# Transformer layer: banded and dilated attention, gated mixing, top-4 expert feed-forward

A Trainium2 kernel in raw Bass, and a series of changes to it. Each change is traced through the code, then its result is given.

The kernel projects 256 tokens with split high and low matmul operands, runs eight A heads and twelve B heads of attention as 16 units, gates and mixes the results, and then applies 32 experts before a last normalisation. Each engine has its own instruction queue, and hand-placed semaphores order them. In the attention loop the Tensor engine writes scores into `ps` banks 2 to 5, the Vector engine takes row maxima into `stat`, the Scalar engine exponentiates, and the Vector engine divides. Expert weights arrive as six pieces per expert through the nine slots of `ring`, which reuse memory of earlier stages: `attn`, `work`, `v_tok`, `wg`, `wu`, `wd` and the area at `xn_at`. The sync queue loads a piece once a semaphore shows that the slot's earlier readers are finished, and in the steady state that semaphore is `pieces_used`.

## The kernel

This version passes the check below. Parts that the changes do not touch are left out, as marked.

~~~python
from contextlib import ExitStack
import concourse.bass as bass
from concourse import mybir
P = 128
D = 1024
KT = D // P
SEQ = 256
NB = SEQ // P
HD = 64
HEADS_A = 8
HEADS_G = 4
DILATIONS = (1, 4, 16)
BAND = 128
NG = len(DILATIONS)
WIDTH_A = HEADS_A * HD
WIDTH_B = NG * HEADS_G * HD
QKV = 3 * WIDTH_A + 3 * WIDTH_B
ROT = 16
SCALE = HD ** -0.5
EPS = 1e-5
E = 32
TOP_K = 4
SLOTS = 64
MAX_OVER = SEQ * TOP_K // (SLOTS + 1)
PIECES = 6
RING = 9
RUN = 4
PARTS = 4
LIMIT = 7.0
ALPHA = 1.702
FAR = 4096.0
HIDE = -1.0e30
F32 = mybir.dt.float32
F32R = mybir.dt.float32r
I32 = mybir.dt.int32
U32 = mybir.dt.uint32
ALU = mybir.AluOpType
ACT = mybir.ActivationFunctionType
AX = mybir.AxisListType
CHUNK = 512
QK_CHUNKS = {0: 0, 1: 4, 3: 8, 4: 12, 5: 16}
V_CHUNKS = {2: (0, 512), 6: (512, 512), 7: (1024, 256)}
GATE_CHUNK0 = 8
N_CHUNKS = 12
CHUNK_COL = [0, 512, 1024, 1536, 2048, 2560, 3072, 3584, 3840, 4352, 4864, 5376]
QA, KA, QB, KB = 0, 4, 8, 14
C_ID, C_TRI, C_ONE, C_IOTA, C_EID, C_COS, C_SIN, C_PAIR = 0, 128, 256, 384, 448, 449, 481, 513
N_CONST = 577
MASK_A = [(0, 128), (128, 256)]
MASK_B = [(384, 384), (768, 768)]
N_MASK = 1536
# ... lines 52 to 78 left out
def layer(nc, x, ln_mix_g, w_in, b_gate_a, b_gate_b, w_o_a, w_o_b, w_out, ln_ffn_g, w_router, b_router,
          w_gate, b_gate, w_up, b_up, w_down, b_down, ln_final_g, consts, masks, out):
    ctx = ExitStack()
    def sb(name, shape, dt=F32):
        return ctx.enter_context(nc.sbuf_tensor(name, shape, dt))
    def sem(name):
        return ctx.enter_context(nc.semaphore(name))
    with ctx:
# ... lines 87 to 104 left out
        o_hi, o_lo = [t[:].rearrange("p b k t -> p (b k t)").rearrange("p (k t) -> p k t", t=SEQ) for t in (h_hi, h_lo)]
        attn = sb("attn", [P, 20 * SEQ + N_MASK])
        qk_t = attn[:, 0:20 * SEQ].rearrange("p (k t) -> p k t", t=SEQ)
        msk = attn[:, 20 * SEQ:20 * SEQ + N_MASK]
        mix_t = qk_t[:, 0:8, :]
        gates_at = nc.sbuf_base + (-nc.sbuf_base) % 32
        gates = sb("gates", [P, 2, KT, SEQ])
        o_t = sb("o_t", [P, 6, SEQ])
        work_at = nc.sbuf_base + (-nc.sbuf_base) % 32
        work_at = nc.sbuf_base + (-nc.sbuf_base) % 32
        work = sb("work", [P, 4608])
        v_tok = sb("v_tok", [P, NB, 1280])
        slot_wv = nc.alloc_sbuf_tensor_at("slot_wv", [P, RUN, D], F32, offset=work_at + 2560 * 4)
        slot_xh = nc.alloc_sbuf_tensor_at("slot_xh", [P, RUN, D], F32, offset=xn_at)
        stage = [work[:, 0:512], work[:, 512:1024]]
        rot_a = work[:, 1024:1152]
        rot_b = work[:, 1152:1280]
        probs = [work[:, 0:768], work[:, 768:1536]]
        masked = [work[:, 1536:2304], work[:, 2304:3072]]
        p_t = [work[:, 3072:3840], work[:, 3840:4608]]
        cst = sb("cst", [P, N_CONST])
        rows = sb("rows", [24, P])
        rows_f = sb("rows_f", [2, RUN * P])
        cols = sb("cols", [P, 32])
        bias_at = nc.sbuf_base + (-nc.sbuf_base) % 32
        bias_raw = sb("bias_raw", [P, 2, 512])
        bias_tab = nc.alloc_sbuf_tensor_at("bias_tab", [P, 2, 512], F32R, offset=bias_at)
        b_dn = [v_tok[0:E, 1, 768:1280], msk[0:E, D:D + 512]]
        w_rt = sb("w_rt", [P, KT, E])
        b_rt = sb("b_rt", [P, E])
        g_fin = attn[:, 0:D]
        y_out = wg[:, 0:NB, :]
        stat = sb("stat", [P, 64])
        ring = [attn[:, 8 * SEQ:24 * SEQ].rearrange("p (k c) -> p k c", c=D), slot_wv]
        ring += [t[:, 4 * j:4 * j + 4, :] for t in (wg, wu, wd) for j in range(2)] + [slot_xh]
        def every_fourth(ap, r):
            return ap[:, :].rearrange("p (c r) -> p r c", r=RUN)[:, r, :]
        def tile2k(g, k):
            return gates[:, g, k:k + 2, :].rearrange("p a t -> p (a t)")
        x_rows, g_act, sig, u_act, a_rows = tile2k(0, 0), tile2k(0, 2), tile2k(0, 4), tile2k(0, 6), tile2k(1, 0)
        x_g = tile2k(1, 2).rearrange("p (k c) -> p k c", c=SLOTS)
        y_bufs = [gates[:, 1, 4:8, :].rearrange("p a t -> p (a t)"), attn[:, D:2 * D]]
        a_t = o_t[:, 0:2, :].rearrange("p a t -> p (a t)").rearrange("p (k c) -> p k c", c=SLOTS)
        sel_t = o_t[:, 2, :]
        sel = work[:, 0:128].rearrange("p (b c) -> p b c", c=SLOTS)
        pick_bias = nc.alloc_sbuf_tensor_at("pick_bias", [P, 2 * SLOTS], F32R, offset=work_at + 128 * 4)
        bias_hi = nc.alloc_sbuf_tensor_at("bias_hi", [P, 2, 512], F32R, offset=gates_at)
        sel_p = work[:, 1536:1792].rearrange("p (b c) -> p b c", c=2 * SLOTS)
        iota_o = work[:, 256:320]
        pick = [work[:, at:at + 128].rearrange("p (k e) -> p k e", e=E) for at in (384, 512)]
        pick_p = work[:, 640:768].rearrange("p (k e) -> p k e", e=E)
# ... lines 156 to 167 left out
        ps = ctx.enter_context(nc.psum_tensor("ps", [P, 8, 512], F32))
        G, U, X, DN, Y = 0, 1, 2, 3, 4
        PROJ = ((0, 1), (4, 5))
        MIX = (0, 1, 6, 7)
# ... lines 172 to 226 left out
        N_UNITS = len(units)
        def unit_rows(u):
            kind, h, b = units[u]
            if kind == "a":
                return [(0, 0, 128, MASK_A[0][0]), (1, 128, 256, MASK_A[1][0])]
            return [(b, 0, MASK_B[b][1], MASK_B[b][0])]
# ... lines 233 to 240 left out
        def unit_out(u):
            kind, h, b = units[u]
            return (h // 2 if kind == "a" else 4 + h // 2), h % 2
        def width(u):
            return len(unit_blocks(u)) * P
        def parts_after(u):
            return [(GATE_CHUNK0 + 1 + u // 4, q) for q in ((0,), (1,), (2, 3), ())[u % 4]]
# ... lines 248 to 251 left out
        def _(sp):
            sp.dma_start(xs[:, 0, :], x_v[0]).then_inc(ld_x[0], 16)
            def chunk(c):
                if c >= 4:
                    sp.wait_ge(proj_done, NB * (c - 3))
                n = V_CHUNKS[c][1] if c in V_CHUNKS else CHUNK
                sp.dma_start(slots[c % 4][:, :, 0:n], win_v[:, :, CHUNK_COL[c]:CHUNK_COL[c] + n])\
                  .then_inc(ld_chunk[c % 4], 16)
            def piece(n, e):
                m, j = n % PIECES // 2, n % 2
                sp.dma_start(ring[n % RING][:], expert_v[m][e, j]).then_inc(ld_ring[n % RING], 16)
            sp.dma_start(cst[:], consts).then_inc(ld_cst, 16)
            for q in range(PARTS):
# ... lines 265 to 268 left out
            for r in range(1, 3):
                sp.dma_start(rows[8 * r:8 * r + 8, :], row_v[r]).then_inc(ld_rows, 16)
            sp.dma_start(rows_f[:], ln_ffn_g[0].rearrange("(j c) -> j c", c=RUN * P)).then_inc(ld_rows, 16)
            chunk(4)
            sp.dma_start(msk, masks).then_inc(ld_msk, 16)
            for part in range(2):
                for h in range(2):
                    at = 2 * E * part + E * h
                    sp.dma_start(bias_raw[at:at + E, 0, :], b_gate[0][:, 512 * h:512 * h + 512]).then_inc(ld_bias, 16)
                    sp.dma_start(bias_raw[at:at + E, 1, :], b_up[0][:, 512 * h:512 * h + 512]).then_inc(ld_bias, 16)
            sp.dma_start(w_rt[:].rearrange("p (j r) e -> p j r e", r=RUN), w_router[0].rearrange("(j p r) e -> p j r e", p=P, r=RUN))\
              .then_inc(ld_small, 16)
            sp.dma_start(b_rt[:], b_router.broadcast_to([P, E])).then_inc(ld_small, 16)
            for c in range(5, N_CHUNKS):
                chunk(c)
            sp.wait_ge(gate_done, 8)
            sp.dma_start(woa, w_o_a[0].rearrange("(k p) n -> p k n", p=P)).then_inc(ld_wo, 16)
            sp.dma_start(wob, w_o_b[0].rearrange("(k p) n -> p k n", p=P)).then_inc(ld_wo, 16)
            for h in range(2):
                sp.wait_ge(gate_done, 12 + 4 * h)
                sp.dma_start(wo[:, 4 * h:4 * h + 4, :], w_out[0].rearrange("(k p) n -> p k n", p=P)[:, 4 * h:4 * h + 4, :])\
                  .then_inc(ld_wout, 16)
            sp.wait_ge(scored, N_UNITS)
            sp.wait_ge(row_max, n_soft[N_UNITS])
            piece(0, 0)
            sp.wait_ge(pv_done, N_UNITS // 2)
            piece(1, 0)
            for h in range(2):
                sp.dma_start(b_dn[h], b_down[0][:, 512 * h:512 * h + 512]).then_inc(ld_bdn, 16)
            sp.wait_ge(oproj_done, KT)
            for n in range(2, 6):
                piece(n, 0)
            for n in range(6, 8):
                sp.wait_ge(wo_used, 2 * (n - 5))
                piece(n, 1)
            sp.dma_start(g_fin, ln_final_g.rearrange("(a d) -> a d", a=1).broadcast_to([P, D])).then_inc(ld_gfin, 16)
            sp.wait_ge(logit_done, NB)
            piece(8, 1)
            for n in range(RING, E * PIECES):
                sp.wait_ge(pieces_used, n - RING + 1)
                piece(n, n // PIECES)
            sp.wait_ge(over_ready, 1)
            count = sp.value_load(over_i[0:1, 16:17], min_val=0, max_val=MAX_OVER)
            with sp.If(count > 0):
                with sp.Fori(0, count) as k:
                    e = sp.value_load(over_i[0:1, bass.ds(k, 1)], min_val=0, max_val=E - 1)
                    for q in range(PIECES):
                        sp.wait_ge(pieces_used, (k + E - 1) * PIECES + q + 1)
                        piece(E * PIECES + q, e)
            for b in range(NB):
                for h in range(2):
                    sp.wait_ge(fin_ready, 2 * b + h + 1)
                    sp.dma_start(out_v[b][:, 512 * h:512 * h + 512], y_out[:, b, 512 * h:512 * h + 512]).then_inc(stored, 16)
            sp.wait_ge(stored, 32 * NB)
        @block.gpsimd
        def _(pool):
            pool.memset(stat[:, 60:62], -0.5).then_inc(neg_half, 1)
            pool.wait_ge(neg_half, 1)
            for n in range(3 * NB):
                pool.wait_ge(var_ready, n + 1)
                pool.tensor_tensor(stat[:, 12 + n:13 + n], stat[:, 6 + n:7 + n], stat[:, 60:61], ALU.pow)\
                    .then_inc(rstd_ready, 1)
        @block.scalar
        def _(act):
            act.dma_start(rows[0:8, :], row_v[0]).then_inc(ld_mix, 16)
            def split_hi(c, q):
                n = V_CHUNKS[c][1] if c in V_CHUNKS else CHUNK
                act.activation(w_hi[:, c % 2, 2 * q:2 * q + 2, 0:n], slots[c % 4][:, 2 * q:2 * q + 2, 0:n], ACT.Copy)\
                   .then_inc(hi_ready, 1)
            def chunk_loaded(c):
                if c == N_CHUNKS:
                    act.wait_ge(ld_wo, 32)
                else:
                    act.wait_ge(ld_chunk[c % 4], 16 * (c // 4 + (c % 4 > 0)))
            def split_hi_chunk(c):
                chunk_loaded(c)
                for q in range(PARTS):
                    split_hi(c, q)
# ... lines 347 to 349 left out
            act.wait_ge(ld_x[1], 16)
            act.activation(work[:, 1024:2048], xs[:, 1, :], ACT.Square, accum_out=stat[:, 1:2]).then_inc(sq_act, 1)
            split_hi_chunk(1)
            qk_seen = 0
            for c in range(8):
                for b in range(NB):
                    act.wait_ge(proj_done, NB * c + b + 1)
                    if c in QK_CHUNKS:
                        if qk_seen >= 2:
                            act.wait_ge(qk_turned, qk_seen - 1)
                        act.activation(stage[b], ps[:, PROJ[c % 2][b], :], ACT.Copy).then_inc(proj_read, 1)
                        qk_seen += 1
                    else:
                        at, n = V_CHUNKS[c]
                        act.activation(v_tok[:, b, at:at + n], ps[:, PROJ[c % 2][b], 0:n], ACT.Copy).then_inc(proj_read, 1)
                if c + 2 <= GATE_CHUNK0:
                    split_hi_chunk(c + 2)
            def evac_gate(t):
                act.wait_ge(gate_done, t + 1)
                act.activation(gates[:, t // 8, t % 8, :], ps[:, t % 2, 0:SEQ], ACT.Identity,
                               bias=cols[:, 8 + t:9 + t]).then_inc(gate_read, 1)
            def exps(u):
                for n, (b, at, w, _m) in enumerate(unit_rows(u)):
                    s = n_soft[u] + n
                    act.wait_ge(row_max, s + 1)
                    act.activation(probs[u % 2][:, at:at + w], masked[u % 2][:, at:at + w], ACT.Exp,
                                   bias=stat[:, 20 + (s % 4):21 + (s % 4)], scale=SCALE,
                                   accum_out=stat[:, 24 + (s % 4):25 + (s % 4)]).then_inc(exp_done, 1)
            def evac_o(t):
                act.wait_ge(pv_done, tile_end[t] + 1)
                act.activation(o_t[:, t, :], ps[:, 6 + t % 2, 0:SEQ], ACT.Copy).then_inc(o_ready, 1)
            act.wait_ge(ld_bias, 16 * 8)
            act.activation(bias_hi[2 * E:P], bias_raw[2 * E:P], ACT.Copy).then_inc(bias_hi_ready, 1)
# ... lines 383 to 386 left out
            for u in range(N_UNITS):
# ... lines 388 to 391 left out
                for c, q in parts_after(u):
                    if q == 0:
                        chunk_loaded(c)
                        act.wait_ge(gate_done, 4 * (c - GATE_CHUNK0 - 1))
                    split_hi(c, q)
                while tiles_out < len(tile_end) and 2 * tile_end[tiles_out] + 2 <= u - 1:
                    evac_o(tiles_out)
                    tiles_out += 1
            def split_o(t0, t1):
                act.wait_ge(o_ready, t1)
                act.activation(o_hi[:, t0:t1, :], o_t[:, t0:t1, :], ACT.Copy).then_inc(o_hi_ready, 1)
# ... lines 403 to 415 left out
            def item_sigmoid(n):
                act.wait_ge(g_ready, n + 1)
                act.activation(sig, g_act, ACT.Sigmoid, scale=ALPHA).then_inc(sig_done, 1)
            def turned_selection(pairs, bank=DN):
                act.wait_ge(sel_turned, pairs)
                act.activation(sel_t, ps[:, bank, 0:SEQ], ACT.Copy).then_inc(sel_t_ready, 1)
            def gathered_out(n):
                act.wait_ge(gathered, n + 1)
                act.activation(x_rows, ps[:, X, :], ACT.Copy).then_inc(x_rows_ready, 1)
            def turned_activation(n):
                act.wait_ge(a_turned, n + 1)
                act.activation(a_t.rearrange("p (h j) c -> p j h c", h=2),
                               ps[:, G, :].rearrange("p (j h c) -> p j h c", h=2, c=SLOTS), ACT.Copy)\
                   .then_inc(a_t_ready, 1)
            def item_out(n, side, y_pair):
                act.wait_ge(pieces_used, n * PIECES + 6)
                for h in range(2):
                    act.activation(y_pair[SLOTS * side:SLOTS * side + SLOTS, 512 * h:512 * h + 512],
                                   ps[SLOTS * h:SLOTS * h + SLOTS, DN, :], ACT.Copy).then_inc(y_ready, 1)
# ... lines 435 to 470 left out
        def _(pe):
            def turn(out_ap, in_ap):
                n = in_ap.shape[0]
                return pe.transpose(out_ap, in_ap, ident[0:n, 0:n])
# ... lines 475 to 477 left out
            def turn_input(b):
                pe.wait_ge(xn_ready, b + 1)
                for h in range(2):
                    for k in range(4):
                        mm = turn(ps[:, 2 + 2 * b + h, P * k:P * k + P], xn[:, b, P * (4 * h + k):P * (4 * h + k) + P])
                    mm.then_inc(x_turned, 1)
            qk_turns = 0
            def turn_qk(c):
                nonlocal qk_turns
                for b in range(NB):
                    pe.wait_ge(rotated, qk_turns + 1)
                    if qk_turns >= 2:
                        pe.wait_ge(qk_ready, qk_turns - 1)
                    for k in range(4):
                        mm = turn(ps[:, 2 + b, P * k:P * k + P], stage[b][:, P * k:P * k + P])
                    mm.then_inc(qk_turned, 1)
                    qk_turns += 1
            def lo_by_hi(c, b, bank, n, last=False):
                pe.wait_ge(h_lo_ready, 2 * (b + 1))
                for k in range(KT):
                    mm = pe.matmul(ps[:, bank, 0:n], h_lo[:, b, k, :], w_hi[:, c % 2, k, 0:n],
                                   start=False, stop=(last and k == KT - 1))
                return mm
            def hi_by_lo(c, b, bank, n, last=False):
                for k in range(KT):
                    if k % 2 == 0:
                        pe.wait_ge(lo_ready, PARTS * c + k // 2 + 1)
                    mm = pe.matmul(ps[:, bank, 0:n], h_hi[:, b, k, :], w_lo[:, c % 4, k, 0:n],
                                   start=False, stop=(last and k == KT - 1))
                return mm
            for c in range(8):
# ... lines 509 to 516 left out
                for b in range(NB):
# ... lines 518 to 520 left out
                    if c >= 2:
                        pe.wait_ge(proj_read, NB * (c - 2) + b + 1)
                    for k in range(KT):
                        if k % 4 == 0:
                            pe.wait_ge(h_ready, 2 * b + k // 4 + 1)
                        if k % 2 == 0:
                            pe.wait_ge(hi_ready, PARTS * c + k // 2 + 1)
                        pe.matmul(ps[:, bank, 0:n], h_hi[:, b, k, :], w_hi[:, c % 2, k, 0:n], start=(k == 0), stop=False)
                    if b == 0:
                        lo_by_hi(c, b, bank, n)
                        if c == 0:
                            turn_input(1)
                        mm = hi_by_lo(c, b, bank, n, last=True)
                    else:
                        hi_by_lo(c, b, bank, n)
                        mm = lo_by_hi(c, b, bank, n, last=True)
                    mm.then_inc(proj_done, 1)
                if c >= 1 and (c - 1) in QK_CHUNKS:
                    turn_qk(c - 1)
            def scores(u):
                kind, h, b = units[u]
                base = 2 + 2 * (u % 2)
                if u >= 2:
                    pe.wait_ge(p_ready, u - 1)
                elif u == 1:
                    pe.wait_ge(proj_read, NB * 8)
                if kind == "a":
                    r = HD * (h % 2)
                    q, k = qk_t[r:r + HD, QA + h // 2, :], qk_t[r:r + HD, KA + h // 2, :]
                    pe.matmul(ps[:, base, 0:128], q[:, 0:128], k[:, 0:128], start=True, stop=True)
                    mm = pe.matmul(ps[:, base, 128:384], q[:, 128:256], k[:, 0:256], start=True, stop=True)
                else:
                    keys = P * (b + 1)
                    for g in range(NG):
                        hh = HEADS_G * g + h
                        r = HD * (hh % 2)
                        q, k = qk_t[r:r + HD, QB + hh // 2, :], qk_t[r:r + HD, KB + hh // 2, :]
                        at = g * keys
                        mm = pe.matmul(ps[:, base + at // 512, at % 512:at % 512 + keys], q[:, P * b:P * b + P],
                                       k[:, 0:keys], start=True, stop=True)
                mm.then_inc(scored, 1)
            def gate_tile(t):
                c = GATE_CHUNK0 + t // 4
                if t % 4 == 0:
                    pe.wait_ge(hi_ready, PARTS * (c + 1))
                    pe.wait_ge(lo_ready, PARTS * (c + 1))
                if t >= 2:
                    pe.wait_ge(gate_read, t - 1)
                elif t == 0:
                    pe.wait_ge(proj_read, NB * 7)
                cut = slice(P * (t % 4), P * (t % 4) + P)
                for k in range(KT):
                    pe.matmul(ps[:, t % 2, 0:SEQ], w_hi[:, c % 2, k, cut], h_hi[:, :, k, :], start=(k == 0), stop=False)
                    pe.matmul(ps[:, t % 2, 0:SEQ], w_hi[:, c % 2, k, cut], h_lo[:, :, k, :], start=False, stop=False)
                    mm = pe.matmul(ps[:, t % 2, 0:SEQ], w_lo[:, c % 4, k, cut], h_hi[:, :, k, :],
                                   start=False, stop=(k == KT - 1))
                mm.then_inc(gate_done, 1)
            def turn_probs(u):
                base = 2 + 2 * (u % 2)
                pe.wait_ge(probs_ready, n_soft[u + 1])
                for (_b, at, _k, _v, _f, _l) in unit_blocks(u):
                    mm = turn(ps[:, base + at // 512, at % 512:at % 512 + P], probs[u % 2][:, at:at + P])
                mm.then_inc(p_turned, 1)
            def weigh_values(q):
                t = unit_out(2 * q)[0]
                pe.wait_ge(p_ready, 2 * q + 2)
                if t >= 2:
                    pe.wait_ge(o_ready, t - 1)
                for n in range(len(unit_blocks(2 * q))):
                    for u in (2 * q, 2 * q + 1):
                        (b, at, kb, v, first, last) = unit_blocks(u)[n]
                        half = unit_out(u)[1]
                        mm = pe.matmul(ps[HD * half:HD * half + HD, 6 + t % 2, P * b:P * b + P],
                                       v_tok[:, kb, v:v + HD], p_t[u % 2][:, at:at + P], start=first, stop=last,
                                       skip_group_check=True)
                mm.then_inc(pv_done, 1)
            pe.wait_ge(qk_ready, 10)
            pe.wait_ge(cols_ready, 2)
            scores(0)
            for u in range(N_UNITS):
                gate_tile(u)
                if u + 1 < N_UNITS:
                    scores(u + 1)
                turn_probs(u)
                if u >= 2 and u % 2 == 0:
                    weigh_values(u // 2 - 1)
            weigh_values(N_UNITS // 2 - 1)
            def mixer_product(m, tiles, columns):
                for k in tiles:
                    pe.matmul(ps[:, MIX[m % 4], columns], wo_hi[:, k, P * m:P * m + P], o_hi[:, k, :],
                              start=(k == tiles[0]), stop=False)
                    pe.matmul(ps[:, MIX[m % 4], columns], wo_hi[:, k, P * m:P * m + P], o_lo[:, k, :], start=False, stop=False)
                    mm = pe.matmul(ps[:, MIX[m % 4], columns], wo_lo[:, k, P * m:P * m + P], o_hi[:, k, :],
                                   start=False, stop=(k == tiles[-1]))
                return mm
            def mixer_a(m):
                if m < 2:
                    pe.wait_ge(gate_read, 15 + m)
                elif m >= 4:
                    pe.wait_ge(mix_ready, m - 3)
                mixer_product(m, range(0, 4), slice(0, SEQ))
            pe.wait_ge(lo_ready, PARTS * (N_CHUNKS + 1))
            pe.wait_ge(o_lo_ready, 1)
            mixer_a(0)
            for m in range(KT):
# ... lines 626 to 629 left out
                if m == 0:
                    pe.wait_ge(lo_ready, PARTS * (N_CHUNKS + 1) + 2)
                    pe.wait_ge(o_lo_ready, 2)
                mixer_product(m, range(4, 6), slice(SEQ, 2 * SEQ)).then_inc(oproj_done, 1)
            pe.wait_ge(ld_wout, 32)
            def out_product(b, h, ks=range(KT)):
                for k in ks:
                    if b == 0 and h == 0:
                        pe.wait_ge(mix_ready, k + 1)
                    mm = pe.matmul(ps[:, 2 + 2 * b + h, :], mix_t[:, k, P * b:P * b + P],
                                   wo[:, k, 512 * h:512 * h + 512], start=(k == 0), stop=(k == KT - 1))
                    if (b, h) == (1, 1) and k % 2:
                        mm.then_inc(wo_used, 1)
                if k == KT - 1 and (b, h) != (1, 1):
                    mm.then_inc(wout_done, 1)
            def turn_residual(b, h):
                pe.wait_ge(res_ready, 2 * b + h + 1)
                if b == 1:
                    pe.wait_ge(h_ready, 4 + h + 1)
                for k in range(4):
                    mm = turn(ps[:, 6 + h, P * k:P * k + P], every_fourth(xs[:, b, 512 * h:512 * h + 512], k))
                mm.then_inc(x_turned, 1)
            def logits_of(b, ks=range(KT)):
                for k in ks:
                    if k % 4 == 0:
                        pe.wait_ge(h_ready, 4 + 2 * b + k // 4 + 1)
                    mm = pe.matmul(ps[:, b, 0:E], h_t[:, k, P * b:P * b + P], w_rt[:, k, :],
                                   start=(k == 0), stop=(k == KT - 1))
                if k == KT - 1:
                    mm.then_inc(logit_done, 1)
            out_product(0, 0)
            out_product(0, 1)
            out_product(1, 0)
            pe.wait_ge(ld_small, 16 * 2)
            pe.wait_ge(bias_hi_ready, 2)
            pe.wait_ge(bias_lo_ready, 1)
            turn_residual(0, 0)
            turn_residual(0, 1)
            out_product(1, 1, range(0, 4))
            turn_residual(1, 0)
            out_product(1, 1, range(4, KT))
            logits_of(0, range(0, 4))
            turn_residual(1, 1)
            logits_of(0, range(4, KT))
            logits_of(1)
            pe.wait_ge(chosen_ready, 1)
            pe.matmul(ps[:, X, 0:E], tri, chosen[:, 0, :], start=True, stop=True)
            pe.matmul(ps[:, X, E:2 * E], ones, chosen[:, 0, :], start=True, stop=False)
            pe.wait_ge(chosen_ready, 2)
            pe.matmul(ps[:, X, E:2 * E], tri, chosen[:, 1, :], start=False, stop=True).then_inc(pos_done, 1)
            for b in range(NB):
                mm = pe.matmul(ps[0:E, G, 0:1], chosen[:, b, :], ones[:, 0:1], start=(b == 0), stop=(b == NB - 1))
# ... lines 682 to 690 left out
            def turn_rows(bank, rows_ap):
                for j in range(4):
                    mm = turn(ps[:, bank, P * j:P * j + P], every_fourth(rows_ap, j))
                return mm
            def turn_gathered(n):
                pe.wait_ge(x_rows_ready, n + 1)
                turn_rows(X, x_rows).then_inc(xg_turned, 1)
            def turn_activation(n):
                pe.wait_ge(act_ready, n + 1)
                turn_rows(G, a_rows).then_inc(a_turned, 1)
            def product(m, e, bank, lhs, bias=True, again=None):
                if bias:
                    if m == 0:
# ... lines 704 to 707 left out
                for j in range(2):
                    n = (E if again is not None else e) * PIECES + 2 * m + j
                    pe.wait_ge(ld_ring[n % RING], (n // RING + 1 if again is None else again + (n // RING + 1)) * 16)
                    for r in range(RUN):
                        k = RUN * j + r
                        for h in range(2):
                            mm = pe.matmul(ps[SLOTS * h:SLOTS * h + SLOTS, bank, :], lhs[:, k, :],
                                           ring[n % RING][:, r, 512 * h:512 * h + 512],
                                           start=(k == 0 and not bias), stop=(k == KT - 1), skip_group_check=True)
                    mm.then_inc(pieces_used, 1)
            def down(n, again=None):
                product(2, n, DN, a_t, bias=False, again=again)
            def turn_selection(pairs, outputs, bank=DN):
                if bank == DN:
                    pe.wait_ge(y_ready, outputs)
                pe.wait_ge(selp_ready, pairs)
                for b in range(NB):
                    mm = turn(ps[:, bank, P * b:P * b + P], sel_p[:, b, :])
                mm.then_inc(sel_turned, 1)
# ... lines 727 to 741 left out
            pe.wait_ge(prob_t_ready, 1)
            pe.matmul(ps[0:E, DN, 0:1], tri[0:E, 0:E], tab[:, 32:33], start=True, stop=True).then_inc(ostart_done, 1)
            def pair(i, first=False, last=False):
                for side in range(2):
# ... lines 746 to 752 left out
                    if side == 0 and first:
                        pe.wait_ge(tab_ready, 1)
                        pe.matmul(ps[:, DN, 0:33], ones[0:E, :], tab[:, 0:33], start=True, stop=True).then_inc(tab_done, 1)
                    if not (last and side):
                        turn_gathered(n + 1)
# ... lines 758 to 794 left out
        def _(dve):
            def variance(n):
                dve.tensor_scalar(stat[:, 6 + n:7 + n], stat[:, n:n + 1], 1.0 / D, EPS, ALU.mult, ALU.add)\
                   .then_inc(var_ready, 1)
            def normalise(n, b):
                dve.wait_ge(rstd_ready, n + 1)
                dve.tensor_scalar(xn[:, b, :], xs[:, b, :], stat[:, 12 + n:13 + n], None, ALU.mult)\
                   .then_inc(xn_ready, 1)
# ... lines 803 to 811 left out
            def spread(col, n):
                return col.rearrange("p (k a) -> p k a", a=1).broadcast_to([P, n[0], n[1]])
# ... lines 814 to 825 left out
            def split_lo(c, q):
                n = V_CHUNKS[c][1] if c in V_CHUNKS else CHUNK
                dve.wait_ge(hi_ready, PARTS * c + q + 1)
                dve.tensor_tensor(w_lo[:, c % 4, 2 * q:2 * q + 2, 0:n], slots[c % 4][:, 2 * q:2 * q + 2, 0:n],
                                  w_hi[:, c % 2, 2 * q:2 * q + 2, 0:n], ALU.subtract).then_inc(lo_ready, 1)
            input_out(0)
            split_lo(0, 0)
# ... lines 833 to 850 left out
            for c in range(8):
                for q in range(PARTS):
                    split_lo(c + 1, q)
                if c == 7:
                    dve.wait_ge(rows_turned, 2)
                    dve.tensor_copy(cols[:, 0:24], ps[:, 7, 0:24])
                    dve.tensor_copy(cols[:, 24:32].rearrange("p (j r) -> p r j", r=RUN),
                                    ps[:, 7, 24:32].rearrange("p (r j) -> p r j", r=RUN)).then_inc(cols_ready, 1)
                if c in QK_CHUNKS:
                    for b in range(NB):
                        dve.wait_ge(proj_read, NB * c + b + 1)
                        s = stage[b].rearrange("p (h d) -> p h d", d=HD)
                        ra = rot_a.rearrange("p (h d) -> p h d", d=ROT)
# ... lines 864 to 866 left out
                        if steps:
                            dve.wait_ge(rotated, seen)
                        dve.tensor_tensor(ra, s[:, :, 0:ROT], cos.broadcast_to([P, 8, ROT]), ALU.mult).then_inc(rot_step, 1)
                        dve.tensor_tensor(rb[:, :, 0:8], s[:, :, 8:16], sin[:, :, 0:8].broadcast_to([P, 8, 8]), ALU.mult)\
                           .then_inc(rot_step, 1)
# ... lines 872 to 877 left out
                if c >= 1 and (c - 1) in QK_CHUNKS:
                    qk_out(c - 1)
            dve.wait_ge(ld_msk, 16)
            dve.wait_ge(qk_turned, 10)
            soft_steps = 0
            def row_maxima(u):
                nonlocal soft_steps
                base = 2 + 2 * (u % 2)
                flat = ps[:, base:base + 2, :].rearrange("p a c -> p (a c)")
                dve.wait_ge(scored, u + 1)
                if u >= 2:
                    dve.wait_ge(exp_done, n_soft[u - 1])
                for n, (b, at, w, mk) in enumerate(unit_rows(u)):
                    s = n_soft[u] + n
                    dve.tensor_tensor_reduce(masked[u % 2][:, at:at + w], flat[:, at:at + w], msk[:, mk:mk + w],
                                             1.0, HIDE, ALU.add, ALU.max, stat[:, 28 + n:29 + n]).then_inc(soft_step, 1)
                    soft_steps += 1
                    dve.wait_ge(soft_step, soft_steps)
                    if s >= 4:
                        dve.wait_ge(exp_done, s - 3)
                    dve.tensor_scalar(stat[:, 20 + (s % 4):21 + (s % 4)], stat[:, 28 + n:29 + n], -SCALE, None, ALU.mult)\
                       .then_inc(row_max, 1)
            def divide(u):
                nonlocal soft_steps
                for n, (b, at, w, _m) in enumerate(unit_rows(u)):
                    s = n_soft[u] + n
                    dve.wait_ge(exp_done, s + 1)
                    dve.reciprocal(stat[:, 34 + (s % 4):35 + (s % 4)], stat[:, 24 + (s % 4):25 + (s % 4)]).then_inc(soft_step, 1)
                    soft_steps += 1
                    dve.wait_ge(soft_step, soft_steps)
                    pr = probs[u % 2][:, at:at + w]
                    dve.tensor_scalar(pr, pr, stat[:, 34 + (s % 4):35 + (s % 4)], None, ALU.mult).then_inc(probs_ready, 1)
            def probs_out(u):
                base = 2 + 2 * (u % 2)
                w = width(u)
                dve.wait_ge(p_turned, u + 1)
                if u >= 2:
                    dve.wait_ge(pv_done, u // 2)
                dve.tensor_copy(p_t[u % 2][:, 0:w], ps[:, base:base + 2, :].rearrange("p a c -> p (a c)")[:, 0:w])\
                   .then_inc(p_ready, 1)
            dve.wait_ge(bias_hi_ready, 1)
            dve.tensor_tensor(bias_tab[2 * E:P], bias_raw[2 * E:P], bias_hi[2 * E:P], ALU.subtract).then_inc(bias_lo_ready, 1)
            row_maxima(0)
            for u in range(N_UNITS):
                divide(u)
                if u + 1 < N_UNITS:
                    row_maxima(u + 1)
                for c, q in parts_after(u):
                    split_lo(c, q)
                probs_out(u)
            def split_o(n, t0, t1):
                dve.wait_ge(o_hi_ready, n)
                dve.tensor_tensor(o_lo[:, t0:t1, :], o_t[:, t0:t1, :], o_hi[:, t0:t1, :], ALU.subtract)\
                   .then_inc(o_lo_ready, 1)
            dve.wait_ge(gate_done, 16)
            split_o(1, 0, 5)
            split_lo(N_CHUNKS + 1, 0)
            split_lo(N_CHUNKS + 1, 1)
            split_o(2, 5, 6)
            for m in range(KT):
                dve.wait_ge(gates_ready, 1 if m < 2 else 2)
                dve.wait_ge(oproj_done, m + 1)
                ta, tb = work[:, 512 * (m % 2):512 * (m % 2) + 256], work[:, 512 * (m % 2) + 256:512 * (m % 2) + 512]
                dve.tensor_tensor(ta, ps[:, MIX[m % 4], 0:SEQ], gates[:, 0, m, :], ALU.mult).then_inc(mix_step, 1)
                dve.tensor_tensor(tb, ps[:, MIX[m % 4], SEQ:2 * SEQ], gates[:, 1, m, :], ALU.mult).then_inc(mix_step, 1)
                dve.wait_ge(mix_step, 2 * m + 2)
                dve.tensor_tensor(mix_t[:, m, :], ta, tb, ALU.add).then_inc(mix_ready, 1)
            dve.wait_ge(mix_ready, KT)
            rt = 0
            def step(ins):
                nonlocal rt
                rt += 1
                ins.then_inc(rt_step, 1)
                dve.wait_ge(rt_step, rt)
            def residual(b, h):
                q = slice(512 * h, 512 * h + 512)
                if (b, h) == (1, 1):
                    dve.wait_ge(wo_used, KT // 2)
                else:
                    dve.wait_ge(wout_done, 2 * b + h + 1)
                dve.tensor_tensor(xs[:, b, q], xs[:, b, q], ps[:, 2 + 2 * b + h, :], ALU.add).then_inc(res_ready, 1)
                dve.wait_ge(res_ready, 2 * b + h + 1)
            def squares(b, h):
                q = slice(512 * h, 512 * h + 512)
                step(dve.tensor_tensor_reduce(work[:, 1536 + 512 * h:2048 + 512 * h], xs[:, b, q], xs[:, b, q], 1.0, 0.0,
                                              ALU.mult, ALU.add, stat[:, 44 + 2 * b + h:45 + 2 * b + h]))
            def residual_norm(b):
                step(dve.tensor_tensor(stat[:, 2 + b:3 + b], stat[:, 44 + 2 * b:45 + 2 * b],
                                       stat[:, 45 + 2 * b:46 + 2 * b], ALU.add))
                variance(NB + b)
            def turned_residual(b, h):
                dve.wait_ge(x_turned, 4 + 2 * b + h + 1)
                dve.tensor_tensor(h_t[:, 4 * h:4 * h + 4, P * b:P * b + P],
                                  ps[:, 6 + h, :].rearrange("p (k t) -> p k t", t=P),
                                  spread(cols[:, 24 + 4 * h:24 + 4 * h + 4], (4, P)), ALU.mult).then_inc(h_ready, 1)
# ... lines 973 to 1008 left out
            def pick_biases(e):
                dve.tensor_copy(pick_bias[:].rearrange("p (h c) -> p h c", c=SLOTS),
                                pairs_id[:, :, bass.ds(e, 1)].broadcast_to([P, 2, SLOTS])).then_inc(pick_ready, 1)
            dve.wait_ge(chosen_ready, 2)
            step(dve.tensor_scalar(pos, chosen, FAR, -FAR, ALU.mult, ALU.add))
# ... lines 1014 to 1019 left out
            def at_expert(tab_ap, e):
                return tab_ap[:, :, bass.ds(e, 1)].broadcast_to([P, NB, SLOTS])
            def select(n, e, slot_ids=iota_b):
                dve.tensor_tensor(sel, slot_ids, at_expert(pos, e), ALU.is_equal).then_inc(sel_step, 1)
                dve.wait_ge(sel_step, n + 1)
                dve.tensor_tensor(sel, sel, rstd_b, ALU.mult).then_inc(sel_ready, 1)
            def select_p(steps, side, e, slot_ids=iota_b):
                half = sel_p[:, :, SLOTS * side:SLOTS * side + SLOTS]
                dve.tensor_tensor(half, slot_ids, at_expert(pos, e), ALU.is_equal).then_inc(selp_step, 1)
                dve.wait_ge(selp_step, steps)
                return dve.tensor_tensor(half, half, at_expert(prob, e), ALU.mult)
            def select_pair(i):
                for side in range(2):
                    ins = select_p(i * 2 + (side + 1), side, i * 2 + side)
                ins.then_inc(selp_ready, 1)
            def gathered_out(n):
                dve.wait_ge(xg_turned, n + 1)
                dve.tensor_tensor(x_g.rearrange("p (h j) c -> p j h c", h=2),
                                  ps[:, X, :].rearrange("p (j h c) -> p j h c", h=2, c=SLOTS),
                                  gain, ALU.mult).then_inc(xg_ready, 1)
            def gate_part(n):
                dve.wait_ge(pieces_used, n * PIECES + 2)
                dve.tensor_scalar(g_act, ps[:, G, :], LIMIT, None, ALU.min).then_inc(g_ready, 1)
                dve.wait_ge(sig_done, n + 1)
                dve.tensor_tensor(g_act, g_act, sig, ALU.mult).then_inc(g_step, 1)
            def up_part(n):
                dve.wait_ge(pieces_used, n * PIECES + 4)
                dve.tensor_scalar(u_act, ps[:, U, :], LIMIT, -LIMIT, ALU.min, ALU.max).then_inc(u_step, 1)
                dve.wait_ge(u_step, n + 1)
                dve.wait_ge(g_step, n + 1)
                dve.scalar_tensor_tensor(a_rows, u_act, 1.0, g_act, ALU.add, ALU.mult).then_inc(act_ready, 1)
# ... lines 1051 to 1069 left out
            def overflow_out():
                dve.wait_ge(tab_done, 1)
                step(dve.tensor_copy(offs, ps[:, DN, 0:16]))
                dve.tensor_copy(over_i[0:1, 0:17], ps[0:1, DN, 16:33]).then_inc(over_ready, 1)
# ... lines 1074 to 1128 left out
_INS = ["x", "ln_mix_g", "w_in", "b_gate_a", "b_gate_b", "w_o_a", "w_o_b", "w_out", "ln_ffn_g", "w_router", "b_router",
        "w_gate", "b_gate", "w_up", "b_up", "w_down", "b_down", "ln_final_g"]
def kernel(**inputs):
# ... lines 1132 to 1139 left out
    for name, a in given.items():
        arrays[f"in_{name}_dram"] = a
        args.append(nc.dram_tensor(f"in_{name}_dram", a.shape, _mybir.dt.from_np(a.dtype), kind="ExternalInput").ap())
    out = nc.dram_tensor("out_dram", (1, SEQ, D), _mybir.dt.float32, kind="ExternalOutput").ap()
# ... lines 1144 to 1147 left out
~~~

## The check

Each version is built for the chip and then run in the instruction-level simulator with its race detector on. The run must end, and the outputs must be finite and agree with the reference within bounds. A version can fail by a data race (a PSUM bank conflict among them), a semaphore race, a deadlock, NaN or inf, wrong values, a read of memory that it has not written, or a refusal by the build. The simulator fills memory that was never written with NaN and refuses most reads of bytes that still belong to an earlier tile.

## Change 1, to the kernel above

~~~diff
--- before.py
+++ after.py
@@ -298,15 +298,20 @@
             sp.wait_ge(oproj_done, KT)
             for n in range(2, 6):
                 piece(n, 0)
-            for n in range(6, 8):
-                sp.wait_ge(wo_used, 2 * (n - 5))
-                piece(n, 1)
-            sp.dma_start(g_fin, ln_final_g.rearrange("(a d) -> a d", a=1).broadcast_to([P, D])).then_inc(ld_gfin, 16)
+            sp.wait_ge(mix_ready, KT)
+            piece(6, 1)
+            for h in range(2):
+                sp.wait_ge(wo_used, h + 1)
+                piece(7 + h, 1)
+            for h in range(2):
+                sp.dma_start(b_dn[h], b_down[0][:, 512 * h:512 * h + 512]).then_inc(ld_bdn, 16)
             sp.wait_ge(logit_done, NB)
-            piece(8, 1)
+            piece(9, 1)
             for n in range(RING, E * PIECES):
                 sp.wait_ge(pieces_used, n - RING + 1)
                 piece(n, n // PIECES)
+            sp.wait_ge(pieces_used, E * PIECES - 3)
+            sp.dma_start(g_fin, ln_final_g.rearrange("(a d) -> a d", a=1).broadcast_to([P, D])).then_inc(ld_gfin, 16)
             sp.wait_ge(over_ready, 1)
             count = sp.value_load(over_i[0:1, 16:17], min_val=0, max_val=MAX_OVER)
             with sp.If(count > 0):
~~~

The sync queue issues pieces 6 to 8 under new waits on `mix_ready` and `wo_used`, adds a pair of `b_dn` loads, issues `piece(9, 1)` after `logit_done`, and moves the `g_fin` load near the end. Two things are to be checked: whether the last readers of `ring[6]` to `ring[8]`'s bytes have finished under those waits, and whether `ring[0]` is free when `piece(9, 1)` is issued.

`ring[6]` and `ring[7]` are `wd[:, 0:4, :]` and `wd[:, 4:8, :]`. The kernel holds pieces 6 and 7 for `wo_used` 2 and 4, which `out_product(1, 1)` posts at k = 3 and k = 7; that marks `wo` as lying in those halves. Now `piece(6, 1)` follows `sp.wait_ge(mix_ready, KT)`. The Vector adds behind `mix_ready` wait on `oproj_done`, so on the Tensor queue count 8 reaches no further than the `mixer_product` matmuls. `out_product(0, 0)` stands after those on the Tensor queue. Its k = 0 matmul waits for `mix_ready` 1 and reads `wo[:, 0, 0:512]`, and no add waits for that read. The load of piece 6 overwrites those bytes with nothing between the two: a data race. Piece 7 at `wo_used` 1 is loose too, since rows 4 to 7 are read until count 4.

`ring[9 % RING]` is `ring[0]`, which holds piece 0. `piece(9, 1)` has no wait on `pieces_used`, and the loop from `RING` issues n = 9 again. This second fault stands further down the sync queue, so the race on `wd` is met first.

Verdict: it fails with a data race.

Result: the version failed with a data race.

~~~text
RaceCondition: Single-core race (core 0)
WRITE(wd) without proper synchronization with prior op READ(wd) which is PE instruction #1135, but this WRITE is only synchronized with PE instructions through #1134. The current op is SDMA packets on HWDGE queue of SP (qSPDynamicHW) engines 0,1,2,3,4,5,6,7,8,9,10,11,12,13,14,15 (#44 on engine 0).
Prior Instruction I-2638 :  PE Matmult wait:S[mix_ready]>=1 out=[dt.float32@ps_set+1024:[[4096, 128], [1, 512]]] in=[dt.float32@wd_set:[[8192, 128], [1, 512]], dt.float32@attn_set:[[6656, 128], [1, 128]]] start_tensor_calc=True stop_tensor_calc=False tile_size=(128, 128) tile_position=(0, 0) 
[cut]
~~~

## Change 2, to the kernel above

~~~diff
--- before.py
+++ after.py
@@ -288,7 +288,7 @@
                 sp.wait_ge(gate_done, 12 + 4 * h)
                 sp.dma_start(wo[:, 4 * h:4 * h + 4, :], w_out[0].rearrange("(k p) n -> p k n", p=P)[:, 4 * h:4 * h + 4, :])\
                   .then_inc(ld_wout, 16)
-            sp.wait_ge(scored, N_UNITS)
+            sp.wait_ge(scored, N_UNITS // 2)
             sp.wait_ge(row_max, n_soft[N_UNITS])
             piece(0, 0)
             sp.wait_ge(pv_done, N_UNITS // 2)
@@ -537,44 +537,50 @@
                     mm.then_inc(proj_done, 1)
                 if c >= 1 and (c - 1) in QK_CHUNKS:
                     turn_qk(c - 1)
-            def scores(u):
+            def score_parts(u):
                 kind, h, b = units[u]
                 base = 2 + 2 * (u % 2)
-                if u >= 2:
-                    pe.wait_ge(p_ready, u - 1)
-                elif u == 1:
-                    pe.wait_ge(proj_read, NB * 8)
                 if kind == "a":
                     r = HD * (h % 2)
                     q, k = qk_t[r:r + HD, QA + h // 2, :], qk_t[r:r + HD, KA + h // 2, :]
-                    pe.matmul(ps[:, base, 0:128], q[:, 0:128], k[:, 0:128], start=True, stop=True)
-                    mm = pe.matmul(ps[:, base, 128:384], q[:, 128:256], k[:, 0:256], start=True, stop=True)
+                    return [(ps[:, base, 0:128], q[:, 0:128], k[:, 0:128]),
+                            (ps[:, base, 128:384], q[:, 128:256], k[:, 0:256])]
+                keys = P * (b + 1)
+                parts = []
+                for g in range(NG):
+                    hh = HEADS_G * g + h
+                    r = HD * (hh % 2)
+                    q, k = qk_t[r:r + HD, QB + hh // 2, :], qk_t[r:r + HD, KB + hh // 2, :]
+                    at = g * keys
+                    parts.append((ps[:, base + at // 512, at % 512:at % 512 + keys], q[:, P * b:P * b + P], k[:, 0:keys]))
+                return parts
+            def scores(q):
+                if q >= 1:
+                    pe.wait_ge(p_ready, 2 * q)
                 else:
-                    keys = P * (b + 1)
-                    for g in range(NG):
-                        hh = HEADS_G * g + h
-                        r = HD * (hh % 2)
-                        q, k = qk_t[r:r + HD, QB + hh // 2, :], qk_t[r:r + HD, KB + hh // 2, :]
-                        at = g * keys
-                        mm = pe.matmul(ps[:, base + at // 512, at % 512:at % 512 + keys], q[:, P * b:P * b + P],
-                                       k[:, 0:keys], start=True, stop=True)
+                    pe.wait_ge(proj_read, NB * 8)
+                for even, odd in zip(score_parts(2 * q), score_parts(2 * q + 1)):
+                    for out_ap, lhs, rhs in (even, odd):
+                        mm = pe.matmul(out_ap, lhs, rhs, start=True, stop=True)
                 mm.then_inc(scored, 1)
-            def gate_tile(t):
+            def gate_tile(t, ks=range(KT)):
                 c = GATE_CHUNK0 + t // 4
-                if t % 4 == 0:
-                    pe.wait_ge(hi_ready, PARTS * (c + 1))
-                    pe.wait_ge(lo_ready, PARTS * (c + 1))
-                if t >= 2:
-                    pe.wait_ge(gate_read, t - 1)
-                elif t == 0:
-                    pe.wait_ge(proj_read, NB * 7)
+                if ks[0] == 0:
+                    if t % 4 == 0:
+                        pe.wait_ge(hi_ready, PARTS * (c + 1))
+                        pe.wait_ge(lo_ready, PARTS * (c + 1))
+                    if t >= 2:
+                        pe.wait_ge(gate_read, t - 1)
+                    elif t == 0:
+                        pe.wait_ge(proj_read, NB * 7)
                 cut = slice(P * (t % 4), P * (t % 4) + P)
-                for k in range(KT):
+                for k in ks:
                     pe.matmul(ps[:, t % 2, 0:SEQ], w_hi[:, c % 2, k, cut], h_hi[:, :, k, :], start=(k == 0), stop=False)
                     pe.matmul(ps[:, t % 2, 0:SEQ], w_hi[:, c % 2, k, cut], h_lo[:, :, k, :], start=False, stop=False)
                     mm = pe.matmul(ps[:, t % 2, 0:SEQ], w_lo[:, c % 4, k, cut], h_hi[:, :, k, :],
                                    start=False, stop=(k == KT - 1))
-                mm.then_inc(gate_done, 1)
+                if ks[-1] == KT - 1:
+                    mm.then_inc(gate_done, 1)
             def turn_probs(u):
                 base = 2 + 2 * (u % 2)
                 pe.wait_ge(probs_ready, n_soft[u + 1])
@@ -597,13 +603,17 @@
             pe.wait_ge(qk_ready, 10)
             pe.wait_ge(cols_ready, 2)
             scores(0)
-            for u in range(N_UNITS):
-                gate_tile(u)
-                if u + 1 < N_UNITS:
-                    scores(u + 1)
-                turn_probs(u)
-                if u >= 2 and u % 2 == 0:
-                    weigh_values(u // 2 - 1)
+            gate_tile(0)
+            for q in range(N_UNITS // 2):
+                if q >= 1:
+                    weigh_values(q - 1)
+                turn_probs(2 * q)
+                gate_tile(2 * q + 1)
+                turn_probs(2 * q + 1)
+                if q + 1 < N_UNITS // 2:
+                    gate_tile(2 * q + 2, range(0, 3))
+                    scores(q + 1)
+                    gate_tile(2 * q + 2, range(3, KT))
             weigh_values(N_UNITS // 2 - 1)
             def mixer_product(m, tiles, columns):
                 for k in tiles:
@@ -884,7 +894,7 @@
                 nonlocal soft_steps
                 base = 2 + 2 * (u % 2)
                 flat = ps[:, base:base + 2, :].rearrange("p a c -> p (a c)")
-                dve.wait_ge(scored, u + 1)
+                dve.wait_ge(scored, u // 2 + 1)
                 if u >= 2:
                     dve.wait_ge(exp_done, n_soft[u - 1])
                 for n, (b, at, w, mk) in enumerate(unit_rows(u)):
@@ -919,12 +929,14 @@
             dve.tensor_tensor(bias_tab[2 * E:P], bias_raw[2 * E:P], bias_hi[2 * E:P], ALU.subtract).then_inc(bias_lo_ready, 1)
             row_maxima(0)
             for u in range(N_UNITS):
+                if u % 2 == 0:
+                    row_maxima(u + 1)
                 divide(u)
-                if u + 1 < N_UNITS:
-                    row_maxima(u + 1)
                 for c, q in parts_after(u):
                     split_lo(c, q)
                 probs_out(u)
+                if u % 2 == 1 and u + 1 < N_UNITS:
+                    row_maxima(u + 1)
             def split_o(n, t0, t1):
                 dve.wait_ge(o_hi_ready, n)
                 dve.tensor_tensor(o_lo[:, t0:t1, :], o_t[:, t0:t1, :], o_hi[:, t0:t1, :], ALU.subtract)\
~~~

Scores are computed two units at a time with one `scored` increment per pair, gate tiles may be split, and the Tensor and Vector queues are reordered to suit. Two things are to be checked: whether every wait on `scored` names the count at which its units are complete, and whether the new places of `row_maxima`, `split_lo` and `scores` leave no circular wait among the engines.

Sixteen units make eight pairs, with one `scored` increment on each pair's last matmul. Matmuls complete in program order (the Trainium skill, "TensorE: Matmul & The Clock Gate"), so `u // 2 + 1` covers both units and `N_UNITS // 2` covers all.

`scores(q + 1)` needs `p_ready` 2q + 2 from `probs_out(2 * q + 1)`, which precedes `row_maxima(2 * q + 2)` and needs turns and `weigh_values(q - 1)` that stand earlier on the Tensor queue. The printed waits close no circle.

What decides is `stat[:, 28 + n:29 + n]`. `divide(8)`, with its `exp_done` wait, no longer stands between `row_maxima(8)` and `row_maxima(9)`. These B units have one row each, so both use column 28. Row 16's `tensor_scalar` reads it; unit 9 then waits for `scored` 5 and `exp_done` 16, neither of which covers that read, and its `tensor_tensor_reduce` writes column 28. That is a race. Both instructions stand on the Vector queue, and the check does not accept queue order alone as an order between them.

Verdict: it fails with a data race.

Result: the version failed with a data race.

~~~text
RaceCondition: Single-core race (core 0)
WRITE(stat) without proper synchronization with prior op READ(stat) which is DVE instruction #215, but this WRITE is only synchronized with DVE instructions through #214.
Prior Instruction I-5782 : DVE TensorScalarPtr wait:S[exp_done]>=13 out=[dt.float32@stat_set+20:[[64, 128], [1, 1]]] in=[dt.float32@stat_set+28:[[64, 128], [1, 1]], -0.125] op0=AluOpType.mult reverse0=False op1=AluOpType.bypass reverse1=False apply_transpose=False is_tensor_scalar_addr=False is_scalar_tensor_tensor=False is_tensor_tensor_scan=False negate_second_output=False  update:S[row_max]++1
[cut]
~~~

## Change 3, to the kernel above

~~~diff
--- before.py
+++ after.py
@@ -23,7 +23,7 @@
 SLOTS = 64
 MAX_OVER = SEQ * TOP_K // (SLOTS + 1)
 PIECES = 6
-RING = 9
+RING = 10
 RUN = 4
 PARTS = 4
 LIMIT = 7.0
@@ -111,11 +111,11 @@
         gates = sb("gates", [P, 2, KT, SEQ])
         o_t = sb("o_t", [P, 6, SEQ])
         work_at = nc.sbuf_base + (-nc.sbuf_base) % 32
-        work_at = nc.sbuf_base + (-nc.sbuf_base) % 32
         work = sb("work", [P, 4608])
         v_tok = sb("v_tok", [P, NB, 1280])
         slot_wv = nc.alloc_sbuf_tensor_at("slot_wv", [P, RUN, D], F32, offset=work_at + 2560 * 4)
         slot_xh = nc.alloc_sbuf_tensor_at("slot_xh", [P, RUN, D], F32, offset=xn_at)
+        slot_gt = nc.alloc_sbuf_tensor_at("slot_gt", [P, RUN, D], F32, offset=gates_at)
         stage = [work[:, 0:512], work[:, 512:1024]]
         rot_a = work[:, 1024:1152]
         rot_b = work[:, 1152:1280]
@@ -124,26 +124,27 @@
         p_t = [work[:, 3072:3840], work[:, 3840:4608]]
         cst = sb("cst", [P, N_CONST])
         rows = sb("rows", [24, P])
+        rows_at = nc.sbuf_base + (-nc.sbuf_base) % 32
         rows_f = sb("rows_f", [2, RUN * P])
         cols = sb("cols", [P, 32])
         bias_at = nc.sbuf_base + (-nc.sbuf_base) % 32
         bias_raw = sb("bias_raw", [P, 2, 512])
         bias_tab = nc.alloc_sbuf_tensor_at("bias_tab", [P, 2, 512], F32R, offset=bias_at)
-        b_dn = [v_tok[0:E, 1, 768:1280], msk[0:E, D:D + 512]]
         w_rt = sb("w_rt", [P, KT, E])
         b_rt = sb("b_rt", [P, E])
-        g_fin = attn[:, 0:D]
-        y_out = wg[:, 0:NB, :]
         stat = sb("stat", [P, 64])
         ring = [attn[:, 8 * SEQ:24 * SEQ].rearrange("p (k c) -> p k c", c=D), slot_wv]
-        ring += [t[:, 4 * j:4 * j + 4, :] for t in (wg, wu, wd) for j in range(2)] + [slot_xh]
+        ring += [t[:, 4 * j:4 * j + 4, :] for t in (wg, wu) for j in range(2)]
+        ring += [slot_gt, wd[:, 0:4, :], wd[:, 4:8, :], slot_xh]
+        y_out, g_fin = ring[0][:, 0:NB, :], ring[8][:, 0, :]
         def every_fourth(ap, r):
             return ap[:, :].rearrange("p (c r) -> p r c", r=RUN)[:, r, :]
-        def tile2k(g, k):
-            return gates[:, g, k:k + 2, :].rearrange("p a t -> p (a t)")
-        x_rows, g_act, sig, u_act, a_rows = tile2k(0, 0), tile2k(0, 2), tile2k(0, 4), tile2k(0, 6), tile2k(1, 0)
-        x_g = tile2k(1, 2).rearrange("p (k c) -> p k c", c=SLOTS)
-        y_bufs = [gates[:, 1, 4:8, :].rearrange("p a t -> p (a t)"), attn[:, D:2 * D]]
+        x_rows, g_act, sig = work[:, 1792:2304], v_tok[:, 1, 768:1280], attn[:, 24 * SEQ:26 * SEQ]
+        a_rows = nc.alloc_sbuf_tensor_at("a_rows", [P, 512], F32, offset=rows_at)[:]
+        u_act = a_rows
+        y_bufs = [attn[:, 0:D], attn[:, D:2 * D]]
+        b_dn = [y_bufs[1][0:E, 512 * h:512 * h + 512] for h in range(2)]
+        x_g = o_t[:, 3:5, :].rearrange("p a t -> p (a t)").rearrange("p (k c) -> p k c", c=SLOTS)
         a_t = o_t[:, 0:2, :].rearrange("p a t -> p (a t)").rearrange("p (k c) -> p k c", c=SLOTS)
         sel_t = o_t[:, 2, :]
         sel = work[:, 0:128].rearrange("p (b c) -> p b c", c=SLOTS)
@@ -293,8 +294,6 @@
             piece(0, 0)
             sp.wait_ge(pv_done, N_UNITS // 2)
             piece(1, 0)
-            for h in range(2):
-                sp.dma_start(b_dn[h], b_down[0][:, 512 * h:512 * h + 512]).then_inc(ld_bdn, 16)
             sp.wait_ge(oproj_done, KT)
             for n in range(2, 6):
                 piece(n, 0)
@@ -638,7 +637,7 @@
                         pe.wait_ge(mix_ready, k + 1)
                     mm = pe.matmul(ps[:, 2 + 2 * b + h, :], mix_t[:, k, P * b:P * b + P],
                                    wo[:, k, 512 * h:512 * h + 512], start=(k == 0), stop=(k == KT - 1))
-                    if (b, h) == (1, 1) and k % 2:
+                    if (b, h) == (1, 1) and k % 4 == 3:
                         mm.then_inc(wo_used, 1)
                 if k == KT - 1 and (b, h) != (1, 1):
                     mm.then_inc(wout_done, 1)
@@ -657,17 +656,21 @@
                                    start=(k == 0), stop=(k == KT - 1))
                 if k == KT - 1:
                     mm.then_inc(logit_done, 1)
-            out_product(0, 0)
-            out_product(0, 1)
-            out_product(1, 0)
+            low, high = range(0, 4), range(4, KT)
+            for b in range(NB):
+                for h in range(2):
+                    out_product(b, h, low)
+            out_product(0, 0, high)
+            out_product(0, 1, high)
+            out_product(1, 0, high)
             pe.wait_ge(ld_small, 16 * 2)
             pe.wait_ge(bias_hi_ready, 2)
             pe.wait_ge(bias_lo_ready, 1)
             turn_residual(0, 0)
             turn_residual(0, 1)
-            out_product(1, 1, range(0, 4))
+            out_product(1, 1, range(4, 6))
             turn_residual(1, 0)
-            out_product(1, 1, range(4, KT))
+            out_product(1, 1, range(6, KT))
             logits_of(0, range(0, 4))
             turn_residual(1, 1)
             logits_of(0, range(4, KT))
@@ -952,7 +955,7 @@
             def residual(b, h):
                 q = slice(512 * h, 512 * h + 512)
                 if (b, h) == (1, 1):
-                    dve.wait_ge(wo_used, KT // 2)
+                    dve.wait_ge(wo_used, 2)
                 else:
                     dve.wait_ge(wout_done, 2 * b + h + 1)
                 dve.tensor_tensor(xs[:, b, q], xs[:, b, q], ps[:, 2 + 2 * b + h, :], ALU.add).then_inc(res_ready, 1)
~~~

The ring grows to ten slots with `slot_gt`, several expert buffers move, the early `b_dn` loads go, and `out_product` is reordered with fewer `wo_used` increments. Two things are to be checked: whether the sync queue's waits on `wo_used` name counts that `out_product` reaches, and whether every piece and `b_dn` half that is consumed is loaded by the sync queue.

`wo_used` is raised only in `out_product` for `(b, h) == (1, 1)`, now where `k % 4 == 3`. Its three calls cover k = 0 to 3, 4 to 5 and 6 to 7, so it rises at k = 3 and k = 7 and ends at 2. The sync loop is unchanged: `sp.wait_ge(wo_used, 2 * (n - 5))` asks for 2 at n = 6 and for 4 at n = 7. Piece 6 is issued, and then the sync queue stands at count 4 for good.

Piece 7 and everything behind it are never issued. On the Tensor queue `product` for m = 0, e = 1 needs `ld_ring[7]` at 16, so `pieces_used` cannot pass 7, while the Vector engine's `gate_part(1)` waits for 8. No output is stored: deadlock.

Other loads are missing too. The loop over the two `b_dn` halves, with its `.then_inc(ld_bdn, 16)`, is deleted, so `ld_bdn` stays at 0 and its 32 counts can never arrive. Piece 9 is skipped, because the sync code goes from `piece(8, 1)` to n = `RING` = 10. The sync queue parks ahead of both the hole and any expert work, as the output projection ends.

Verdict: it deadlocks.

Result: the version deadlocked.

~~~text
DeadlockException: Deadlock detected!
simulate(): machine quiescent with 45 timeline(s) still parked — deadlock:
  core 0 I-123: parked on SemWait { wait: SyncWait { sync_type: semaphore, id: 129, ant_name: Some("wo_used"), wait_mode: sem_ge_imm, wait_value: Some(4), wait_reg: None }, receive_overhead_ns: 0 }
  core 0 I-2816: parked on DeviceAcquire { device: Engine { engine: PE, component: WAIT_STAGE }, role: OTHER, parts: DeviceParts { mask: 65535, mode: 0 } }
  core 0 I-2816: parked on SemWait { wait: SyncWait { sync_type: semaphore, id: 118, ant_name: Some("ld_bdn"), wait_mode: sem_ge_imm, wait_value: Some(32), wait_reg: None }, receive_overhead_ns: 29 }
  core 0 I-2817: parked on DeviceAcquire { device: Engine { engine: PE, component: WAIT_STAGE }, role: OTHER, parts: DeviceParts { mask: 65535, mode: 0 } }
[cut]
~~~

## Change 4, to the kernel above

~~~diff
--- before.py
+++ after.py
@@ -288,7 +288,7 @@
                 sp.wait_ge(gate_done, 12 + 4 * h)
                 sp.dma_start(wo[:, 4 * h:4 * h + 4, :], w_out[0].rearrange("(k p) n -> p k n", p=P)[:, 4 * h:4 * h + 4, :])\
                   .then_inc(ld_wout, 16)
-            sp.wait_ge(scored, N_UNITS)
+            sp.wait_ge(scored, N_UNITS // 2)
             sp.wait_ge(row_max, n_soft[N_UNITS])
             piece(0, 0)
             sp.wait_ge(pv_done, N_UNITS // 2)
@@ -537,44 +537,50 @@
                     mm.then_inc(proj_done, 1)
                 if c >= 1 and (c - 1) in QK_CHUNKS:
                     turn_qk(c - 1)
-            def scores(u):
+            def score_parts(u):
                 kind, h, b = units[u]
                 base = 2 + 2 * (u % 2)
-                if u >= 2:
-                    pe.wait_ge(p_ready, u - 1)
-                elif u == 1:
-                    pe.wait_ge(proj_read, NB * 8)
                 if kind == "a":
                     r = HD * (h % 2)
                     q, k = qk_t[r:r + HD, QA + h // 2, :], qk_t[r:r + HD, KA + h // 2, :]
-                    pe.matmul(ps[:, base, 0:128], q[:, 0:128], k[:, 0:128], start=True, stop=True)
-                    mm = pe.matmul(ps[:, base, 128:384], q[:, 128:256], k[:, 0:256], start=True, stop=True)
+                    return [(ps[:, base, 0:128], q[:, 0:128], k[:, 0:128]),
+                            (ps[:, base, 128:384], q[:, 128:256], k[:, 0:256])]
+                keys = P * (b + 1)
+                parts = []
+                for g in range(NG):
+                    hh = HEADS_G * g + h
+                    r = HD * (hh % 2)
+                    q, k = qk_t[r:r + HD, QB + hh // 2, :], qk_t[r:r + HD, KB + hh // 2, :]
+                    at = g * keys
+                    parts.append((ps[:, base + at // 512, at % 512:at % 512 + keys], q[:, P * b:P * b + P], k[:, 0:keys]))
+                return parts
+            def scores(q):
+                if q >= 1:
+                    pe.wait_ge(p_ready, 2 * q)
                 else:
-                    keys = P * (b + 1)
-                    for g in range(NG):
-                        hh = HEADS_G * g + h
-                        r = HD * (hh % 2)
-                        q, k = qk_t[r:r + HD, QB + hh // 2, :], qk_t[r:r + HD, KB + hh // 2, :]
-                        at = g * keys
-                        mm = pe.matmul(ps[:, base + at // 512, at % 512:at % 512 + keys], q[:, P * b:P * b + P],
-                                       k[:, 0:keys], start=True, stop=True)
+                    pe.wait_ge(proj_read, NB * 8)
+                for even, odd in zip(score_parts(2 * q), score_parts(2 * q + 1)):
+                    for out_ap, lhs, rhs in (even, odd):
+                        mm = pe.matmul(out_ap, lhs, rhs, start=True, stop=True)
                 mm.then_inc(scored, 1)
-            def gate_tile(t):
+            def gate_tile(t, ks=range(KT)):
                 c = GATE_CHUNK0 + t // 4
-                if t % 4 == 0:
-                    pe.wait_ge(hi_ready, PARTS * (c + 1))
-                    pe.wait_ge(lo_ready, PARTS * (c + 1))
-                if t >= 2:
-                    pe.wait_ge(gate_read, t - 1)
-                elif t == 0:
-                    pe.wait_ge(proj_read, NB * 7)
+                if ks[0] == 0:
+                    if t % 4 == 0:
+                        pe.wait_ge(hi_ready, PARTS * (c + 1))
+                        pe.wait_ge(lo_ready, PARTS * (c + 1))
+                    if t >= 2:
+                        pe.wait_ge(gate_read, t - 1)
+                    elif t == 0:
+                        pe.wait_ge(proj_read, NB * 7)
                 cut = slice(P * (t % 4), P * (t % 4) + P)
-                for k in range(KT):
+                for k in ks:
                     pe.matmul(ps[:, t % 2, 0:SEQ], w_hi[:, c % 2, k, cut], h_hi[:, :, k, :], start=(k == 0), stop=False)
                     pe.matmul(ps[:, t % 2, 0:SEQ], w_hi[:, c % 2, k, cut], h_lo[:, :, k, :], start=False, stop=False)
                     mm = pe.matmul(ps[:, t % 2, 0:SEQ], w_lo[:, c % 4, k, cut], h_hi[:, :, k, :],
                                    start=False, stop=(k == KT - 1))
-                mm.then_inc(gate_done, 1)
+                if ks[-1] == KT - 1:
+                    mm.then_inc(gate_done, 1)
             def turn_probs(u):
                 base = 2 + 2 * (u % 2)
                 pe.wait_ge(probs_ready, n_soft[u + 1])
@@ -597,13 +603,17 @@
             pe.wait_ge(qk_ready, 10)
             pe.wait_ge(cols_ready, 2)
             scores(0)
-            for u in range(N_UNITS):
-                gate_tile(u)
-                if u + 1 < N_UNITS:
-                    scores(u + 1)
-                turn_probs(u)
-                if u >= 2 and u % 2 == 0:
-                    weigh_values(u // 2 - 1)
+            gate_tile(0)
+            for q in range(N_UNITS // 2):
+                if q >= 1:
+                    weigh_values(q - 1)
+                turn_probs(2 * q)
+                gate_tile(2 * q + 1)
+                turn_probs(2 * q + 1)
+                if q + 1 < N_UNITS // 2:
+                    gate_tile(2 * q + 2, range(0, 3))
+                    scores(q + 1)
+                    gate_tile(2 * q + 2, range(3, KT))
             weigh_values(N_UNITS // 2 - 1)
             def mixer_product(m, tiles, columns):
                 for k in tiles:
@@ -919,12 +929,14 @@
             dve.tensor_tensor(bias_tab[2 * E:P], bias_raw[2 * E:P], bias_hi[2 * E:P], ALU.subtract).then_inc(bias_lo_ready, 1)
             row_maxima(0)
             for u in range(N_UNITS):
+                if u % 2 == 0:
+                    row_maxima(u + 1)
                 divide(u)
-                if u + 1 < N_UNITS:
-                    row_maxima(u + 1)
                 for c, q in parts_after(u):
                     split_lo(c, q)
                 probs_out(u)
+                if u % 2 == 1 and u + 1 < N_UNITS:
+                    row_maxima(u + 1)
             def split_o(n, t0, t1):
                 dve.wait_ge(o_hi_ready, n)
                 dve.tensor_tensor(o_lo[:, t0:t1, :], o_t[:, t0:t1, :], o_hi[:, t0:t1, :], ALU.subtract)\
~~~

Scores are computed two units at a time with one `scored` increment per pair, gate tiles may be split, and `row_maxima` calls move within the Vector queue's loop. Two things are to be checked: whether the `ps` banks that `scores` rewrites have been read once `p_ready` reaches `2 * q`, and whether `scored` reaches each count that `row_maxima` waits for.

`scores(q)` rewrites banks among 2 to 5, at most two for each unit of the pair. `p_ready` is raised once per unit by the copy in `probs_out`, which reads those banks after `turn_probs` filled them. Count 2q therefore means that the copies of all units through 2q - 1 are done, and each copy follows its unit's `row_maxima` through `row_max`, `exp_done`, `probs_ready` and `p_turned`. The banks are free.

`scored` now rises once per pair, while `row_maxima(u)` still waits for `u + 1`. After `scores(0)` it is 1, and `row_maxima(0)` passes. At u = 0 the Vector queue next runs `row_maxima(1)`, which waits for 2. That increment belongs to `scores(1)`, placed after `turn_probs(0)` and `turn_probs(1)`. `turn_probs(0)` waits for `probs_ready` at `n_soft[1]` = 2, raised by `divide(0)`, which stands behind `row_maxima(1)`. Tensor and Vector wait for each other: deadlock.

A second mismatch lies further on: `scored` ends at 8, while `row_maxima(15)` asks for 16. The loop stops at count 2 and never gets there.

Verdict: it deadlocks.

Result: the version deadlocked.

~~~text
DeadlockException: Deadlock detected!
simulate(): machine quiescent with 62 timeline(s) still parked — deadlock:
  core 0 I-102: parked on SemWait { wait: SyncWait { sync_type: semaphore, id: 161, ant_name: Some("gate_done"), wait_mode: sem_ge_imm, wait_value: Some(8), wait_reg: None }, receive_overhead_ns: 0 }
  core 0 I-1897: parked on DeviceAcquire { device: Engine { engine: PE, component: WAIT_STAGE }, role: OTHER, parts: DeviceParts { mask: 65535, mode: 0 } }
  core 0 I-1897: parked on SemWait { wait: SyncWait { sync_type: semaphore, id: 156, ant_name: Some("probs_ready"), wait_mode: sem_ge_imm, wait_value: Some(2), wait_reg: None }, receive_overhead_ns: 29 }
  core 0 I-1898: parked on DeviceAcquire { device: Engine { engine: PE, component: WAIT_STAGE }, role: OTHER, parts: DeviceParts { mask: 65535, mode: 0 } }
[cut]
~~~

## Change 5, to the kernel above

~~~diff
--- before.py
+++ after.py
@@ -288,7 +288,7 @@
                 sp.wait_ge(gate_done, 12 + 4 * h)
                 sp.dma_start(wo[:, 4 * h:4 * h + 4, :], w_out[0].rearrange("(k p) n -> p k n", p=P)[:, 4 * h:4 * h + 4, :])\
                   .then_inc(ld_wout, 16)
-            sp.wait_ge(scored, N_UNITS)
+            sp.wait_ge(scored, N_UNITS // 2)
             sp.wait_ge(row_max, n_soft[N_UNITS])
             piece(0, 0)
             sp.wait_ge(pv_done, N_UNITS // 2)
~~~

The sync queue's wait on `scored` ahead of `piece(0, 0)` is lowered from `N_UNITS` to `N_UNITS // 2`, and the `row_max` wait after it stays. Two things are to be checked: whether `row_max` at `n_soft[N_UNITS]` implies that every `scores` call has finished reading the `qk_t` bytes under `ring[0]`, and whether it implies that every `row_maxima` read of `msk` there has finished.

`ring[0]` is `attn[:, 8 * SEQ:24 * SEQ]`, columns 2048 to 6144: `qk_t` tiles 8 to 19, which the B scores read, and the first 1024 columns of `msk`. Eight A units with two rows and eight B units with one make `n_soft[N_UNITS]` 24. `row_max` rises once per row, so 24 needs every row of `row_maxima(15)`, which begins with `dve.wait_ge(scored, u + 1)`, that is 16. `scored` rises on the last matmul of each unit, and matmuls complete in program order (the Trainium skill, "TensorE: Matmul & The Clock Gate"). At `row_max` 24 all sixteen `scores` calls have finished reading `qk_t`, and the lowered wait for 8 removes no ordering.

The `msk` reads are the 24 `tensor_tensor_reduce` instructions. Each raises `soft_step`, and `dve.wait_ge(soft_step, soft_steps)` stands between it and the `tensor_scalar` that raises `row_max`. Every increment of `row_max` thus follows the completed mask read of its own row, and 24 increments mean 24 finished reads. `piece(0, 0)` writes into bytes that nobody reads any more.

Verdict: it passes the check.

Result: the version passed the check.
